# A change to a kernel

A Trainium2 kernel in raw Bass. Each change is traced through the code before it is run; then its result is given, and at the end why.

## The inputs

From the reference program:

~~~python
D_MODEL = 1024
BATCH = 1
SEQ = 512
DEPTH = 1
DEC_BATCH = 8
DEC_SEQ = 8
PAST_LEN = 4096
PAGE_SIZE = 128
HEAD_DIM = 64
N_HEADS_FOX = 8
N_HEADS_DIL = 8
DIL_PATTERNS = ((128, 1), (512, 4), (2048, 16))
N_GROUPS = len(DIL_PATTERNS)
D_FOX = N_HEADS_FOX * HEAD_DIM
D_DIL = N_HEADS_DIL * HEAD_DIM
D_FF = 4 * D_MODEL
ROPE_THETA = 10000.0
EPS = 1e-6
Q_BLOCK = 128
FORGET_BIAS_MIN = 2.0
FORGET_BIAS_MAX = 9.0
D_IN = 3 * D_FOX + N_HEADS_FOX + N_GROUPS * 3 * D_DIL + 2 * D_MODEL
kernel_name = "fox_dilated_gated_hybrid_step"
_drawn_inputs = setup_inputs
def setup_inputs(seed: int = 0) -> dict:
    key = jax.random.key(seed)
    ks = iter(jax.random.split(key, 32))
    nrm = lambda shape, scale=1.0: scale * jax.random.normal(next(ks), shape, jnp.float32)
    n_pages = PAST_LEN // PAGE_SIZE
    n_phys = -(-5 * DEC_BATCH * n_pages // 4)
    head_bias = jnp.linspace(FORGET_BIAS_MIN, FORGET_BIAS_MAX, N_HEADS_FOX, dtype=jnp.float32)
    inp = {}
    inp['x_prompt'] = nrm((BATCH, SEQ, D_MODEL))
    inp['x_sample'] = nrm((DEC_BATCH, DEC_SEQ, D_MODEL))
    inp['cache_fox_k'] = nrm((DEPTH, n_phys, PAGE_SIZE, N_HEADS_FOX, HEAD_DIM))
    inp['cache_fox_v'] = nrm((DEPTH, n_phys, PAGE_SIZE, N_HEADS_FOX, HEAD_DIM))
    inp['cache_fox_logf'] = jax.nn.log_sigmoid(head_bias + nrm((DEPTH, n_phys, PAGE_SIZE, N_HEADS_FOX), 0.5))
    for g, (w, _r) in enumerate(DIL_PATTERNS):
        inp['cache_win%d_kv' % (g + 1)] = nrm((DEPTH, DEC_BATCH, min(w, PAST_LEN), 2, N_HEADS_DIL, HEAD_DIM))
    inp['page_table'] = jax.random.permutation(next(ks), n_phys)[: DEC_BATCH * n_pages].reshape(
        DEC_BATCH, n_pages).astype(jnp.int32)
    inp['norm1_g'] = 1.0 + nrm((DEPTH, D_MODEL), 0.05)
    inp['w_in'] = nrm((DEPTH, D_MODEL, D_IN), D_MODEL ** -0.5)
    inp['b_forget'] = head_bias + nrm((DEPTH, N_HEADS_FOX), 0.1)
    inp['qn_fox_g'] = 1.0 + nrm((DEPTH, HEAD_DIM), 0.05)
    inp['kn_fox_g'] = 1.0 + nrm((DEPTH, HEAD_DIM), 0.05)
    inp['qn_dil_g'] = 1.0 + nrm((DEPTH, N_GROUPS, HEAD_DIM), 0.05)
    inp['kn_dil_g'] = 1.0 + nrm((DEPTH, N_GROUPS, HEAD_DIM), 0.05)
    inp['w_branch_a'] = nrm((DEPTH, D_FOX, D_MODEL), D_FOX ** -0.5)
    inp['w_branch_b'] = nrm((DEPTH, D_DIL, D_MODEL), D_DIL ** -0.5)
    inp['w_out'] = nrm((DEPTH, D_MODEL, D_MODEL), D_MODEL ** -0.5)
    inp['norm2_g'] = 1.0 + nrm((DEPTH, D_MODEL), 0.05)
    inp['w_up'] = nrm((DEPTH, D_MODEL, D_FF), D_MODEL ** -0.5)
    inp['w_down'] = nrm((DEPTH, D_FF, D_MODEL), D_FF ** -0.5)
    return inp
def setup_inputs(seed=0):
    import zlib
    import numpy as np
    out = dict(_drawn_inputs(seed))
    spreads = {}
    factors = {'qn_fox_g': 8.0, 'qn_dil_g': 8.0}
    for name, (base, spread) in spreads.items():
        noise = np.random.default_rng([zlib.crc32(name.encode()), seed]).standard_normal(out[name].shape)
        drawn = base * np.exp(spread * noise) if base else spread * noise
        out[name] = __import__('jax').numpy.asarray(drawn.astype(out[name].dtype))
    for name, factor in factors.items():
        out[name] = (out[name] * factor).astype(out[name].dtype)
    return out
~~~

## The kernel

This version passes the check below. Parts that the changes do not touch are left out, as marked.

~~~python
from contextlib import ExitStack
import numpy as np
import concourse.bass as bass
from concourse import mybir
F32 = mybir.dt.float32
F32R = mybir.dt.float32r
I32 = mybir.dt.int32
ALU = mybir.AluOpType
ACT = mybir.ActivationFunctionType
AX = mybir.AxisListType
P = 128
D_MODEL = 1024
SEQ = 512
DEC_BATCH = 8
DEC_SEQ = 8
# ... lines 16 to 18 left out
HEADS = 8
HEAD_DIM = 64
D_HEADS = HEADS * HEAD_DIM
PAIRS = HEADS // 2
DIL = ((128, 1), (512, 4), (2048, 16))
SETS = 1 + len(DIL)
# ... lines 25 to 28 left out
KT = D_MODEL // P
N_SAMPLE = DEC_BATCH * DEC_SEQ
N_TOK = SEQ + N_SAMPLE
# ... lines 32 to 35 left out
Q_TILES = SEQ // P
# ... lines 37 to 48 left out
RESIDUES = DIL[1][1]
NATURAL_SETS = 2
# ... lines 51 to 61 left out
def project_tokens(nc, a, sem, ident, qk_raw, k_raw, pages, early_in):
    with ExitStack() as ctx:
        def sb(name, shape, dt=F32):
            return ctx.enter_context(nc.sbuf_tensor(name, shape, dt))
# ... lines 66 to 150 left out
        def slab_source(n):
            if n < N_SLABS:
                s, j = n // 6, n % 6
                col = s * 3 * D_HEADS + (HEADS if s else 0) + (j // 2) * D_HEADS
                rows = w_in[(j % 2) * 512:(j % 2) * 512 + 512, col:col + D_HEADS]
# ... lines 156 to 171 left out
        def _(sp):
# ... lines 173 to 222 left out
            def copy_windows(b):
                for g in (0, 1):
                    keep = DIL[g][0] - DEC_SEQ
# ... lines 226 to 458 left out
        def _(ve):
# ... lines 460 to 542 left out
            with ve.Fori(0, SETS) as s:
                for c in range(2):
                    scale = (float(HEAD_DIM) ** -0.5, 1.0)[c]
# ... lines 546 to 587 left out
        def _(pe):
# ... lines 589 to 650 left out
            def half_chunk(s, c, half):
                slot = half
                first = s == 0 and c == 0 and half == 0
# ... lines 654 to 705 left out
FOX, WIN = 0, 1
# ... lines 707 to 711 left out
WIN_NEW = len(DIL) * DEC_SEQ
# ... lines 713 to 717 left out
NEW_VALUES_AT = (9, 11)
# ... lines 719 to 757 left out
        for behind, stage in stages:
# ... lines 759 to 770 left out
def straight(runs, length, *stages):
    for n in range(runs * length + max(behind for behind, _ in stages)):
        for behind, stage in stages:
            at, i = divmod(n - behind, length)
            if 0 <= at < runs:
                stage(at, i)
# ... lines 777 to 780 left out
def raw_part(of_keys, s):
    return 2 * of_keys + (s < NATURAL_SETS)
# ... lines 783 to 789 left out
def load_group(nc, sp, a, what, raw, slots, pages, held_pages, b, i):
# ... lines 791 to 804 left out
    rows = a["windows"][w][0, bass.ds(b, 1)].rearrange("a (m r) k h d -> m (a r) k (h d)", r=DIL[w][1])
    sp.dma_start(raw[:, i % RAW_RING, 0:tiles, :], rows[:, at:at + tiles, 0 if what == "K" else 1, :]).then_inc(slots[i % RAW_RING], 16)
def attend_sample(nc, a, sem, ident, o_t, qk_raw, ahead, k_raw, pages, early_in):
    with ExitStack() as ctx:
        def sb(name, shape, dt=F32):
            return ctx.enter_context(nc.sbuf_tensor(name, shape, dt))
# ... lines 811 to 852 left out
        o_ps = ps("o_ps", [P, 512])
# ... lines 854 to 937 left out
        def _(gp):
# ... lines 939 to 941 left out
            def lay_queries(kind, b):
                sets = slice(0, 1) if kind == FOX else slice(1, SETS)
                view = q_st[:, sets, :].rearrange("p s (q n) -> p s q n", n=144)
                for hh in range(2):
                    rows = slice(64 * hh, 64 * hh + 64)
# ... lines 947 to 965 left out
            def values_lo(b, i):
                slot, tiles = i % VV_RING, group_tiles(i)
                if isinstance(b, int) and b == 0 and i == 0:
                    gp.wait_ge(vs_stored, 16 * 2 * SETS)
                if not late_values(b, i):
                    done(gp, v_hi, group_index(b, i))
                    gp.tensor_tensor(vv_lo[:, slot, 0:tiles, :], v_raw[:, i % RAW_RING, 0:tiles, :], vv_hi[:, slot, 0:tiles, :].bitcast(F32),
                                     ALU.subtract).then_inc(v_lo, 1)
                if i in NEW_VALUES_AT:
                    done(gp, v_summed, group_index(b, LAST) - PER_BATCH)
                    gp.wait_ge(new_zeroed, 3)
                    hold(gp)
                    kind, first, count = ((FOX, 0, DEC_SEQ), (WIN, DEC_SEQ, WIN_NEW))[NEW_VALUES_AT.index(i)]
                    rows = a["vn_s"][b].rearrange("c r d -> r c d").bitcast(F32R)
                    gp.dma_start(vn[0:count, :, kind, :], rows[first:first + count]).then_inc(vn_in, 16)
# ... lines 981 to 989 left out
            gp.tensor_tensor(kn_lo[:], kn_raw, kn_hi[:].bitcast(F32), ALU.subtract).then_inc(parts_lo, 1)
# ... lines 991 to 994 left out
            def first_pair(j):
                def stage(b, i):
                    if b == DEC_BATCH - 1 and i == LAST:
                        piece_lo(gp, ahead, 0, j)
# ... lines 999 to 1001 left out
        def _(act):
# ... lines 1003 to 1005 left out
            for dst, src in ((qn_hi, qn_raw), (kn_hi, kn_raw)):
                act.activation(dst[:], src, ACT.Copy).then_inc(parts_hi, 1)
            def load_bias(b, i):
# ... lines 1009 to 1013 left out
                rows = a["sfx_s"][bass.ds(b, 1), :, :, cols].rearrange("a h c n -> (a h c) n").unsqueeze(1)
# ... lines 1015 to 1020 left out
            def out_low(b, i):
# ... lines 1022 to 1029 left out
                act.activation(o_low[:], o_ps[HT:2 * HT, :], ACT.Copy, scale=r_den[HT:2 * HT, kind:kind + 1]).then_inc(o_low_done, 1)
            def exponentials(b, i):
# ... lines 1032 to 1037 left out
            def keys_hi(b, i):
                if isinstance(b, int) and b == 0 and i == 6:
                    act.wait_ge(sample_v_in, 16)
                    act.activation(vs_hi, vs_raw, ACT.Copy).then_inc(vs_hi_done, 1)
# ... lines 1042 to 1049 left out
                act.activation(kt_hi[:, slot, :, 0:n], ktp[:, i % 2, :, 0:n], ACT.Copy).then_inc(k_hi, 1)
            def values_hi(b, i):
                slot, tiles = i % VV_RING, group_tiles(i)
                if isinstance(b, int) and b == 0 and i == 0:
                    act.wait_ge(vs_stored, 16 * 2 * SETS)
                arrived(act, v_in, b, i)
                done(act, v_summed, group_index(b, i) - VV_RING)
                act.activation(vv_hi[:, slot, 0:tiles, :], v_raw[:, i % RAW_RING, 0:tiles, :], ACT.Copy).then_inc(v_hi, 1)
            def first_pair(j):
                def stage(b, i):
                    if b < DEC_BATCH - 1 or i < LAST:
                        return
                    if j == 0:
                        done(act, s_done, group_index(b, LAST))
                    piece_hi(act, ahead, j)
# ... lines 1065 to 1068 left out
        def _(ve):
# ... lines 1070 to 1073 left out
            ve.tensor_tensor(qn_lo[:], qn_raw, qn_hi[:].bitcast(F32), ALU.subtract).then_inc(parts_lo, 1)
            def keys_lo(b, i):
                slot, n = i % KT_RING, group_tiles(i) * P
                done(ve, k_hi, group_index(b, i))
                ve.tensor_tensor(kt_lo[:, slot, :, 0:n], ktp[:, i % 2, :, 0:n], kt_hi[:, slot, :, 0:n].bitcast(F32),
                                 ALU.subtract).then_inc(k_lo, 1)
# ... lines 1080 to 1110 left out
            def scores_sum(b, i):
# ... lines 1112 to 1122 left out
                for at, lo, hi, part in lots:
                    last = ve.tensor_tensor_reduce(out=scores[kind][:, at:at + hi - lo], in0=s_ps[0:HT, i % S_RING, lo:hi], in1=s_tmp[:, i % 2, lo:hi],
                                                   scale=1.0, scalar=-3.0e38, op0=ALU.add, op1=ALU.max, accum_out=mx_parts[:, part:part + 1])
                last.then_inc(s_done, 1)
            def probs_lo(b, i):
# ... lines 1128 to 1132 left out
                ve.tensor_tensor(pt[:, slot, 0:tiles, 1, :], pt_ps[:, 0:tiles * HT].rearrange("p (i n) -> p i n", n=HT),
                                 pt[:, slot, 0:tiles, 0, :].bitcast(F32), ALU.subtract).then_inc(p_lo, 1)
            def values_lo(b, i):
                if not late_values(b, i):
                    return
                slot, tiles = i % VV_RING, group_tiles(i)
                done(ve, v_hi, group_index(b, i))
                ve.tensor_tensor(vv_lo[:, slot, 0:tiles, :], v_raw[:, i % RAW_RING, 0:tiles, :], vv_hi[:, slot, 0:tiles, :].bitcast(F32),
                                 ALU.subtract).then_inc(v_lo_late, 1)
# ... lines 1142 to 1150 left out
            def denominator(b, i):
# ... lines 1152 to 1157 left out
                for rows in (slice(0, HT), slice(HT, 2 * HT)):
                    ve.reciprocal(r_den[rows, kind:kind + 1], den[:, kind:kind + 1]).then_inc(r_den_done, 1)
# ... lines 1160 to 1172 left out
            def out_diagonal(b, i):
# ... lines 1174 to 1178 left out
                for hh in range(2):
                    rows = slice(64 * hh, 64 * hh + 64)
# ... lines 1181 to 1190 left out
        def _(pe):
            for s in (k_turned, k_scored, p_turned, v_summed):
                pe.sem_inc(s, PER_BATCH)
            def turn_probs(b, i):
# ... lines 1195 to 1205 left out
                if group_last(i):
                    n, rows = tiles * P, new_rows(i)
# ... lines 1208 to 1256 left out
SPREAD, NEAR, FAR = 0, 1, 2
FOX_TILES = Q_TILES * (Q_TILES + 1) // 2
GROUPS = ((SPREAD, (0, 1)), (SPREAD, (2, 3)), (NEAR, (2, 3)), (NEAR, (0, 1)), (FAR, (3,)), (FAR, (2,)), (FAR, (0, 1)))
STEPS = len(GROUPS)
S_BANKS, T_BANKS, STATS = 3, 2, 3
FIRST_SLOT = (0, 2 * Q_TILES, 4 * Q_TILES - 1)
P_SLOTS = FIRST_SLOT[FAR] + FOX_TILES + 3
SPREAD_JOBS, NEAR_JOBS, FAR_JOBS = ((0,), (1,), (2, 3)), ((0, 2), (1, 3)), ((0, 1), (2, 3))
SPREAD_BEHIND, NEAR_BEHIND, FAR_BEHIND = (6, 7, 9), (10, 11), (12, 13)
KEEP_BEHIND, EXP_P_BEHIND, TURN_BEHIND, LOW_BEHIND = 1, 2, 4, 5
PART_ORDER = (2, 3, 1, 0)
PIECES = ((0, 2), (0, 3), (None, 2), (None, 3), (0, 1), (None, 1), (0, 0), (None, 0), (1, 2), (1, 3), (1, 1), (1, 0))
PIECE_STEP = (0, 0, 1, 1, 2, 4, 5, 7, 3, 4, 5, 7)
# ... lines 1270 to 1275 left out
PIECES_BEHIND, FIRST_PIECES_BEHIND = 8, 16
# ... lines 1277 to 1282 left out
HI_OF = {None: "k_hi", 0: "q_hi", 1: "upper_hi"}
def raw_cols(ahead, hh, s):
    rows = slice(0, P) if hh is None else slice(64 * hh, 64 * hh + 64)
    return ahead["raw"][rows, 1 if hh is None else 0, s * SEQ:(s + 1) * SEQ]
def part_of(ahead, p, part, hh, s):
    return ahead["k"][p % 2][:, part, s] if hh is None else ahead["q"][64 * hh:64 * hh + 64, part, hh, s]
def clear_part(ve, ahead, n):
    hh, sets = n // 2, slice(0, NATURAL_SETS) if n % 2 else slice(NATURAL_SETS, SETS)
    ve.memset(ahead["q"][64 - 64 * hh:128 - 64 * hh, :, hh, sets].bitcast(F32), 0.0).then_inc(ahead["zeroed"], 1)
def piece_hi(act, ahead, j):
    hh, s = PIECES[j]
    act.wait_ge(ahead["raw_in"][raw_part(hh is None, s)], 16)
    act.activation(part_of(ahead, 0, 0, hh, s), raw_cols(ahead, hh, s), ACT.Copy).then_inc(ahead[HI_OF[hh]], 1)
def piece_lo(eng, ahead, p, j):
    hh, s = PIECES[j]
    eng.wait_ge(ahead[HI_OF[hh]], sum(h == hh for h, _ in PIECES) * p + sum(h == hh for h, _ in PIECES[:j + 1]))
    done = ahead["upper_lo" if hh == 1 else "part_lo"]
    eng.tensor_tensor(part_of(ahead, p, 1, hh, s), raw_cols(ahead, hh, s), part_of(ahead, p, 0, hh, s).bitcast(F32), ALU.subtract).then_inc(done, 1)
def unit_tiles(kind, n):
    if kind == SPREAD:
# ... lines 1303 to 1307 left out
def unit_cols(i, n):
    kind, units = GROUPS[i]
    first = sum(len(unit_tiles(kind, m)) for m in units if units.index(m) < units.index(n)) * P
    return slice(first, first + len(unit_tiles(kind, n)) * P)
# ... lines 1312 to 1314 left out
def early_prompt(nc, raw_at, qk_raw):
# ... lines 1316 to 1322 left out
    ahead = dict(raw=qk_raw, share_last=at("share_last3", [P, 3, SEQ], F32, offset=tail_at),
                 spread_last=at("spread_last3", [P, SEQ], F32, offset=tail_at + 4 * 3 * SEQ),
                 rows_last=at("rows_last3", [P, P], F32, offset=tail_at + 4 * 4 * SEQ), q=at("q_parts3", [P, 2, 2, SETS, SEQ], F32R, offset=q_at),
                 k=[at(f"k_parts3{n}", [P, 2, SETS, SEQ], F32R, offset=(k_at, small_at + SMALL_ROOM)[n]) for n in range(2)],
                 masks=at("masks3", [P, 4 * P], F32, offset=small_at),
                 bias=at("bias3", [P, 2, FOX_TILES * P], F32, offset=small_at + 4 * (4 * P)))
    for name in ("q_hi", "k_hi", "part_lo", "upper_hi", "upper_lo", "zeroed", "masks_in", "shares_sent", "share_in"):
        ahead[name] = nc.alloc_semaphore(f"ahead_{name}")
    for name, count in (("raw_in", 4), ("bias_in", 2)):
        ahead[name] = [nc.alloc_semaphore(f"ahead_{name}{n}") for n in range(count)]
    return ahead
def by_residue(x):
    return x.rearrange("p (m r) -> p r m", r=RESIDUES)
def by_part(x):
    return x.rearrange("p (r m) -> p r m", r=RESIDUES)
# ... lines 1338 to 1340 left out
def attend_prompt(nc, a, sem, ident, o_t, ahead, o_all, w_raw, slab_loaded, lead):
    with ExitStack() as ctx:
        def sb(name, shape, dt=F32):
            return ctx.enter_context(nc.sbuf_tensor(name, shape, dt))
        def ps(name, shape):
            return ctx.enter_context(nc.psum_tensor(name, shape, F32))
        base = nc.sbuf_base
        share = sb("share3", [P, 3, SEQ])
        o_spread = sb("o_spread3", [P, 2, SEQ])
        stat = sb("stat3", [P, STATS, 3, 2, Q_TILES])
# ... lines 1351 to 1357 stand in the diff
        sb("query_room3", [P, 2, 2, SETS, SEQ])
        v_hi = sb("v_hi3", [P, V_RING, Q_TILES, P], F32R)
        v_lo = sb("v_lo3", [P, V_RING, Q_TILES, P], F32R)
        sb("key_room3", [P, (GAP + SMALL_ROOM) // 4 + 2 * 2 * SETS * SEQ])
        v_raw = w_raw[:, 1].rearrange("p (s t n) -> p s t n", s=SETS, t=Q_TILES)
        probs = sb("probs3", [P, sum(group_cols(i) for i in range(STEPS))])
        pt_hi = sb("pt_hi3", [P, P_SLOTS, P], F32R)
        pt_lo = sb("pt_lo3", [P, P_SLOTS, P], F32R)
        q, k, masks, bias = (ahead[n] for n in ("q", "k", "masks", "bias"))
        raw_in, q_hi, k_hi, part_lo, upper_lo, zeroed, masks_in, bias_in = (ahead[n] for n in ("raw_in", "q_hi", "k_hi", "part_lo", "upper_lo", "zeroed", "masks_in", "bias_in"))
# ... lines 1368 to 1371 left out
        o_ps = ps("o_ps3", [P, 3, 512])
        v_in, v_hi_done, v_lo_done, held = sem("values_in3"), sem("v_hi_done3"), sem("v_lo_done3"), sem("held3")
        sample_kept, lead_hi, lead_w = sem("sample_kept3"), sem("lead_hi3"), sem("lead_w3")
        scored, kept, exp_done, turned, turned_hi, turned_lo = (
            sem(n) for n in ("scored3", "kept3", "exp_done3", "turned3", "turned_hi3", "turned_lo3"))
        weighed = [sem(f"weighed3{n}") for n in range(3)]
        copied = [sem(f"copied3{n}") for n in range(3)]
        diag_done, far_inverted = sem("diag_done3"), sem("far_inverted3")
# ... lines 1380 to 1387 stand in the diff
        def after(eng, s, count):
            if count > 0:
                eng.wait_ge(s, count)
        def rows_of(h):
            return slice(64 * (h % 2), 64 * (h % 2) + 64)
        def spread_of(p):
            return ahead["spread_last"][:] if p == PAIRS - 1 else o_spread[:, p % 2, :]
# ... lines 1395 to 1398 left out
        def turned_parts(i):
# ... lines 1400 to 1403 left out
            first = FIRST_SLOT[kind] + (2 * units[0] if kind == SPREAD else max(0, 2 * units[0] - 1))
            return [(slice(0, count * P), slice(first, first + count))]
        block = ctx.enter_context(nc.Block())
        @block.sync
        def _(sp):
# ... lines 1409 to 1433 left out
            def bias_ahead(h, i):
                if i == 0 and h + 2 < HEADS:
                    sp.wait_ge(kept, STEPS * (h + 1))
                    hold(sp)
                    load_bias_of(sp, a, ahead, h + 2)
            def send_near(h, i):
                if i == 0:
                    sp.wait_ge(near_kept, h + 1)
                    sp.dma_start(a["stat_s"][h].rearrange("c (q p) -> (c q) p", p=P), near_rows[0:NEAR_ROWS, h % 2, :]).then_inc(near_sent, 16)
# ... lines 1443 to 1448 stand in the diff
            def send_shares(h, i):
                if i == 0:
                    sp.wait_ge(shares_kept, h + 1)
                    sp.dma_start(a["share_s"][h].rearrange("c (r m) -> (c r) m", m=P), rows_out(h)).then_inc(shares_sent, 16)
            def take_shares(h, i):
                if i == 0 and h < HEADS - 1:
                    sp.wait_ge(shares_sent, 16 * (h + 1))
                    after(sp, scaled, h // 2)
# ... lines 1457 to 1462 left out
            straight(HEADS, STEPS, (1, raw_keys_ahead), (4, raw_queries_ahead), (6, values_ahead), (8, bias_ahead), (9, send_near), (10, take_near),
# ... lines 1464 to 1467 left out
        def _(gp):
            def pieces_lo(j):
                def stage(h, i):
                    p = h // 2 + 1
                    if i == 0 and h % 2 == 0 and p < PAIRS:
                        piece_lo(gp, ahead, p, j)
                        if j in PARTNER:
                            n = PARTNER.index(j)
                            gp.wait_ge(part_lo, LOWER_PIECES * p + j + 1)
                            piece_lo(gp, ahead, p, LOWER_PIECES + n)
                            gp.wait_ge(upper_lo, UPPER_PIECES * p + n + 1)
                return PIECES_BEHIND + PIECE_STEP[j] + 1, stage
            def values_lo(w, first):
                def stage(h, i):
                    p = 0 if first else h // 2 + 1
                    if i == 0 and h % 2 == 0 and p < PAIRS and not (first and h):
                        gp.wait_ge(v_hi_done, SETS * p + w + 1)
                        gp.tensor_tensor(v_lo[:, v_slot(p, w)], v_raw[:, w], v_hi[:, v_slot(p, w)].bitcast(F32), ALU.subtract).then_inc(v_lo_done, 1)
                return (FIRST_V_AT if first else V_AT)[w] + 1, stage
            def mask_diagonals(h, i):
                if i:
                    return
                tiles = bias[:, h % 2, :].rearrange("p (t n) -> p t n", n=P)
                causal = masks[:, 0:P].unsqueeze(1).to_broadcast([P, 2, P])
                gp.wait_ge(bias_in[h % 2], 16 * (h // 2 + 1))
# ... lines 1493 to 1506 stand in the diff
                gp.wait_ge(gap_exp, h + 1)
                gp.tensor_tensor(parts[:, 0, :], gap[:, 0, :], near_stat[:, h % STATS, 1, :], ALU.mult)
                gp.tensor_tensor(parts[:, 1, :], gap[:, 1, :], stat[:, h % STATS, SPREAD, 1, :], ALU.mult).then_inc(parts_done, 1)
                gp.wait_ge(parts_done, h + 1)
                gp.tensor_tensor(whole[:], parts[:, 0, :], parts[:, 1, :], ALU.add).then_inc(whole_done, 1)
            def divide(h, i):
                if i:
                    return
                gp.wait_ge(whole_inverted, h + 1)
                after(gp, shares_turned, h - 1)
                gp.tensor_tensor(shares[:, h % 2, 1:3, :], gap[:], r_whole[:].unsqueeze(1).to_broadcast([P, 2, RESIDUES]), ALU.mult).then_inc(shares_done, 1)
            def scale(h, i):
# ... lines 1519 to 1522 left out
                gp.wait_ge(copied[SPREAD], h + 1)
                x, near, far = by_part(o_spread[:, p % 2, :]), by_residue(o_all[:, PAIRS + p, 0:SEQ]), o_all[:, p, 0:SEQ]
                gp.tensor_tensor(x, x, by_part(share[:, 2, :]), ALU.mult)
                gp.wait_ge(copied[NEAR], h + 1)
                gp.tensor_tensor(near, near, by_part(share[:, 1, :]), ALU.mult).then_inc(scaled_apart, 1)
                gp.wait_ge(scaled_apart, p + 1)
                gp.tensor_tensor(near, near, x, ALU.add)
                gp.wait_ge(copied[FAR], h + 1)
                gp.tensor_tensor(far, far, share[:, 0, :], ALU.mult).then_inc(scaled, 1)
            def weights_lo(h, i):
                if h == HEADS - 1 and i == 0:
                    gp.wait_ge(lead_w, 1)
                    gp.tensor_tensor(w0_lo[:], w_raw[:, 0], w0_hi[:].bitcast(F32), ALU.subtract)
# ... lines 1536 to 1542 stand in the diff
                kind, units = GROUPS[i]
                act.wait_ge(kept, STEPS * h + i + 1)
                if kind == FAR:
                    after(act, far_inverted, h + 1 - STATS)
                for n in units:
                    x, (least_of, sum_of) = probs[:, prob_cols(i, n)], (stat[:, h % STATS, kind, c, n:n + 1] for c in range(2))
                    last = act.activation(x, x, ACT.Exp, scale=-1.0, bias=least_of, accum_out=sum_of)
                last.then_inc(exp_done, 1)
            def turns_hi(h, i):
                kind = GROUPS[i][0]
                jobs = len((SPREAD_JOBS, NEAR_JOBS, FAR_JOBS)[kind])
                after(act, weighed[kind], jobs * h - (1 if kind == SPREAD and i == 0 else 0))
                act.wait_ge(turned, STEPS * h + i + 1)
                for cols, places in turned_parts(i):
                    last = act.activation(pt_hi[:, places, :], t_ps[:, (STEPS * h + i) % T_BANKS, cols].rearrange("p (k n) -> p k n", n=P), ACT.Copy)
                last.then_inc(turned_hi, 1)
            def first_hi(j):
                def stage(h, i):
                    if h == 0 and i == 0:
                        piece_hi(act, ahead, j)
                return FIRST_PIECE_STEP[j - LOWER_PIECES], stage
            def pieces_hi(j):
                def stage(h, i):
                    p, (hh, s) = h // 2 + 1, PIECES[j]
                    if i or h % 2 or p == PAIRS:
                        return
                    act.wait_ge(raw_in[raw_part(hh is None, s)], 16 * (p + 1))
                    if hh is None:
                        after(act, scored, 2 * STEPS * (p - 1))
                    else:
                        act.wait_ge(scored, STEPS * (2 * p - 2 + hh) + {2: 2, 3: 2, 1: 4, 0: STEPS}[s])
                    act.activation(part_of(ahead, p, 0, hh, s), raw_cols(ahead, hh, s), ACT.Copy).then_inc(ahead[HI_OF[hh]], 1)
                return PIECES_BEHIND + PIECE_STEP[j], stage
            def values_hi(w, first):
                def stage(h, i):
                    p = 0 if first else h // 2 + 1
                    if i == 0 and h % 2 == 0 and p < PAIRS and not (first and h):
                        act.wait_ge(v_in, 16 * SETS * (p + 1))
                        old_pair, old = divmod(SETS * p + w - V_RING, SETS)
                        if old_pair >= 0:
                            kind = (SPREAD, SPREAD, NEAR, FAR)[old]
                            act.wait_ge(weighed[kind], len((SPREAD_JOBS, NEAR_JOBS, FAR_JOBS)[kind]) * 2 * (old_pair + 1))
                        act.activation(v_hi[:, v_slot(p, w)], v_raw[:, w], ACT.Copy).then_inc(v_hi_done, 1)
# ... lines 1586 to 1600 stand in the diff
                    act.wait_ge(part_lo, LOWER_PIECES * PAIRS)
                    act.wait_ge(upper_lo, UPPER_PIECES * PAIRS)
                    act.activation(w0_hi[:], w_raw[:, 0], ACT.Copy).then_inc(lead_w, 1)
            def split_lead(h, i):
                if h < HEADS - 1 or i < STEPS - 1:
                    return
                act.wait_ge(scored, STEPS * HEADS)
                act.wait_ge(sample_kept, 1)
                act.wait_ge(scaled, PAIRS - 1)
                for kind in (FOX, WIN):
# ... lines 1611 to 1618 stand in the diff
            def keep(h, i):
                at, (kind, units) = STEPS * h + i, GROUPS[i]
                if at == 0:
                    ve.wait_ge(masks_in, 16)
                if i == 0:
                    after(ve, shares_done, h + 1 - STATS)
                if i == STEPS - 3:
                    ve.wait_ge(diag_done, h + 1)
                if h:
                    ve.wait_ge(turned, at - STEPS + 1)
                ve.wait_ge(scored, at + 1)
                hold(ve)
                for n in units:
# ... lines 1632 to 1635 left out
                    else:
                        added = masks[:, 0:2 * P] if kind == SPREAD else masks[:, 4 * P - wide:4 * P]
                    last = ve.tensor_tensor_reduce(out=probs[:, prob_cols(i, n)], in0=s_ps[:, at % S_BANKS, cols], in1=added,
                                                   scale=-1.0, scalar=3.0e38, op0=ALU.add, op1=ALU.min, accum_out=stat[:, h % STATS, kind, 0, n:n + 1])
                last.then_inc(kept, 1)
            def clear_rest(n):
                def stage(h, i):
                    if h == 0 and i == 0:
                        clear_part(ve, ahead, n + 1)
                return ZERO_STEP[n], stage
            def keep_shares(h, i):
                if i == 0:
                    ve.wait_ge(shares_turned, h + 1)
                    ve.wait_ge(turned_hi, min(STEPS * (h + 2), STEPS * HEADS))
                    after(ve, shares_sent, 16 * (h - 1))
                    ve.tensor_copy(rows_out(h), t_ps[0:SHARE_ROWS, (STEPS * (h + 2) - 1) % T_BANKS, SEQ - P:SEQ]).then_inc(shares_kept, 1)
            def turns_lo(h, i):
                at = STEPS * h + i
                ve.wait_ge(turned_hi, at + 1)
                if i == 3:
                    ve.wait_ge(near_turned, h + 1)
                    after(ve, near_sent, 16 * (h - 1))
                    ve.tensor_copy(near_rows[0:NEAR_ROWS, h % 2, :], t_ps[0:NEAR_ROWS, at % T_BANKS, SEQ - P:SEQ]).then_inc(near_kept, 1)
                for cols, places in turned_parts(i):
# ... lines 1660 to 1673 stand in the diff
                        piece_lo(ve, ahead, 0, j)
                return FIRST_PIECE_STEP[j - LOWER_PIECES] + 1, stage
            def invert_far(h, i):
                if i == 0:
# ... lines 1678 to 1692 stand in the diff
                    ve.tensor_copy(o_all[rows_of(h), PAIRS + h // 2, 0:SEQ], o_ps[rows_of(h), NEAR, :]).then_inc(copied[NEAR], 1)
            def copy_far(h, i):
# ... lines 1695 to 1701 stand in the diff
            ve.tensor_tensor(left_lo[:, part, 0:N_TOK], o_all[:, part, :], left_hi[:, part, 0:N_TOK].bitcast(F32), ALU.subtract)
        @block.tensor
        def _(pe):
            def score(h, i):
                at, p, (kind, units) = STEPS * h + i, h // 2, GROUPS[i]
                if i in (0, 2, 4):
# ... lines 1708 to 1710 left out
                after(pe, kept, at - S_BANKS + 1)
                hold(pe)
                for n in units:
                    cols = unit_cols(i, n)
                    if kind == SPREAD:
# ... lines 1716 to 1722 left out
                last.then_inc(scored, 1)
            def turn(h, i):
                at = STEPS * h + i
                pe.wait_ge(exp_done, at + 1)
                after(pe, turned_lo, at - T_BANKS + 1)
                hold(pe)
                if i == 3:
                    pe.transpose(t_ps[0:NEAR_ROWS, at % T_BANKS, SEQ - P:SEQ], stat[:, h % STATS, NEAR].rearrange("p c q -> p (c q)"), ident[:]).then_inc(near_turned, 1)
                first = prob_cols(i, GROUPS[i][1][0]).start
                for n in range(group_cols(i) // P):
                    last = pe.transpose(t_ps[:, at % T_BANKS, n * P:(n + 1) * P], probs[:, first + n * P:first + (n + 1) * P], ident[:])
                last.then_inc(turned, 1)
            def turn_shares(h, i):
                if i == 0:
                    pe.wait_ge(shares_done, h + 1)
                    pe.wait_ge(far_inverted, h + 1)
                    pe.wait_ge(turned_lo, min(STEPS * (h + 2) - T_BANKS, STEPS * HEADS))
                    pe.transpose(t_ps[0:SHARE_ROWS, (STEPS * (h + 2) - 1) % T_BANKS, SEQ - P:SEQ], shares[:, h % 2].rearrange("p c q -> p (c q)"), ident[:]).then_inc(shares_turned, 1)
            def weigh_spread(job):
                def residues(h, i):
# ... lines 1743 to 1746 left out
                    pe.wait_ge(turned_lo, STEPS * h + 1 + job // 2)
                    if job == 0:
                        after(pe, copied[SPREAD], h)
                    hold(pe)
                    for r in SPREAD_JOBS[job]:
                        for j, s in enumerate(range(NATURAL_SETS, SETS)):
                            for m, (v, x) in enumerate(((v_hi, pt_hi), (v_lo, pt_hi), (v_hi, pt_lo))):
                                last = pe.matmul(o_ps[:, SPREAD, r * P:(r + 1) * P], v[:, v_slot(p, j), r, :], x[:, FIRST_SLOT[SPREAD] + 2 * r + j, :],
                                                 start=(j == 0 and m == 0), stop=(j == 1 and m == 2))
                    last.then_inc(weighed[SPREAD], 1)
                return SPREAD_BEHIND[job], residues
            def weigh_near(job):
                def key_rows(h, i):
# ... lines 1760 to 1763 left out
                    pe.wait_ge(turned_lo, STEPS * h + 4)
                    if job == 0:
                        after(pe, copied[NEAR], h)
                    hold(pe)
                    for kt in NEAR_JOBS[job]:
                        count, first = min(2, Q_TILES - kt), FIRST_SLOT[NEAR] + 2 * kt
                        for m, (v, x) in enumerate(((v_hi, pt_hi), (v_lo, pt_hi), (v_hi, pt_lo))):
                            last = pe.matmul(o_ps[:, NEAR, kt * P:(kt + count) * P], v[:, v_slot(p, 2), kt, :], x[:, first:first + count, :],
                                             start=(kt == 0 and m == 0), stop=(kt == Q_TILES - 1 and m == 2))
                    last.then_inc(weighed[NEAR], 1)
                return NEAR_BEHIND[job], key_rows
            def weigh_far(job):
                def key_rows(h, i):
# ... lines 1777 to 1780 left out
                    pe.wait_ge(turned_lo, STEPS * (h + 1))
# ... lines 1782 to 1784 left out
                    for kt in FAR_JOBS[job]:
                        count, first = Q_TILES - kt, FIRST_SLOT[FAR] + 4 * kt
# ... lines 1787 to 1789 left out
                    last.then_inc(weighed[FAR], 1)
# ... lines 1791 to 1800 left out
def finish(nc, a, sem, ident, ahead, o_raw, w_raw, slab_loaded, lead):
    with ExitStack() as ctx:
        def sb(name, shape, dt=F32):
            return ctx.enter_context(nc.sbuf_tensor(name, shape, dt))
# ... lines 1805 to 1810 left out
        first = sb("first4", [P, 2, N_TOK])
# ... lines 1812 to 1833 left out
        win_lo, scaled_apart, scaled = sem("win_lo4"), sem("scaled_apart4"), sem("scaled4")
# ... lines 1835 to 1838 left out
        def _(sp):
# ... lines 1840 to 1856 left out
            def load_out(n):
                rows = a["w_out"][0][(n % 2) * 512:(n % 2) * 512 + 512, (n // 2) * 512:(n // 2) * 512 + 512]
# ... lines 1859 to 1876 left out
            with sp.Fori(0, FF_GROUPS) as g:
# ... lines 1878 to 1881 left out
                for i in range(4):
                    rows = a["w_down"][0][bass.ds(g * D_MODEL + (i % 2) * 512, 512), (i // 2) * 512:(i // 2) * 512 + 512]
# ... lines 1884 to 1895 left out
        def _(gp):
            gp.memset(h[N_SAMPLE:, Q_TILES, :], 0.0).then_inc(pad_zeroed, 1)
            gp.wait_ge(pad_zeroed, 1)
            def split_lo(n, slot):
                gp.wait_ge(slab_hi_done, n + 1)
                gp.tensor_tensor(w_lo[slot][:], w_raw[:, slot, :], w_hi[slot][:].bitcast(F32), ALU.subtract).then_inc(slab_lo_done, 1)
# ... lines 1902 to 1907 left out
        def _(act):
            def slab_part(n, rounds, slot):
                transfers = rounds + min(rounds, 2) if isinstance(rounds, int) else rounds + 2
                act.wait_ge(slab_loaded[slot], 16 * transfers)
                act.activation(w_hi[slot][:], w_raw[:, slot, :], ACT.Copy).then_inc(slab_hi_done, 1)
            act.sem_inc(slab_hi_done, 1)
            for kind in (FOX, WIN):
                act.wait_ge(scaled, kind + 1)
                act.activation(left_hi[:, (kind + 1) * PAIRS - 1, 0:N_TOK], o_raw[:, (kind + 1) * PAIRS - 1, :], ACT.Copy).then_inc(o_hi_done, 1)
            slab_part(1, 1, 1)
            for f in range(KT):
                act.wait_ge(gated, f + 1)
                act.activation(right_hi[:, f, 0:N_TOK], first[:, f % 2, :], ACT.Copy).then_inc(mix_hi, 1)
# ... lines 1921 to 1929 left out
            def turned_hi(t):
                r = tile_rows(t)
                for u in (2 * t, 2 * t + 1):
                    act.wait_ge(hn_turned, u + 1)
                    act.activation(left_hi[:, 4 * (u % 2):4 * (u % 2) + 4, t * P:t * P + r],
                                   acc[:, 3 + 2 * (u % 2), :].rearrange("p (k n) -> p k n", k=4)[:, :, 0:r], ACT.Copy).then_inc(hn_hi, 1)
            act.wait_ge(eps_set, 1)
            act.activation(std[:, 0:1], eps_col[:], ACT.Sqrt)
            def mean_square(t):
# ... lines 1939 to 1943 left out
                act.activation(std[:, t:t + 1], ss[:, t:t + 1], ACT.Sqrt, scale=1.0 / D_MODEL, bias=eps_col[:]).then_inc(std_done, 1)
# ... lines 1945 to 1953 left out
            for g in range(FF_GROUPS):
# ... lines 1955 to 1959 left out
                for f in range(KT):
# ... lines 1961 to 1964 left out
                    if g == 0 and f < 2:
                        act.activation(first[:, f, 0:FIRST_TOK], acc[:, b, 0:FIRST_TOK], ACT.Relu)
                        act.activation(first[:, f, FIRST_TOK:], acc[:, b + 1, 0:N_TOK - FIRST_TOK], ACT.Relu).then_inc(relu_done, 1)
                    else:
                        act.activation(by_half(first[:, f % 2, :]), acc[:, b:b + 2, 0:HALF_TOK], ACT.Relu).then_inc(relu_done, 1)
                    act.wait_ge(u_squared, 8 * g + f + 1)
                    act.activation(right_hi[:, f, 0:N_TOK], second[:, f % 2, :], ACT.Copy).then_inc(u_hi, 1)
# ... lines 1972 to 1976 left out
        def _(ve):
# ... lines 1978 to 1982 left out
            ve.tensor_tensor(left_lo[:, part, 0:N_TOK], o_raw[:, part, :], left_hi[:, part, 0:N_TOK].bitcast(F32), ALU.subtract).then_inc(win_lo, 1)
            share, x = ahead["share_last"], by_part(ahead["spread_last"][:])
            far, near = o_raw[:, PAIRS - 1, 0:SEQ], by_residue(o_raw[:, KT - 1, 0:SEQ])
            ve.wait_ge(ahead["share_in"], 16 * HEADS)
            ve.tensor_tensor(far, far, share[:, 0, :], ALU.mult).then_inc(scaled, 1)
            ve.tensor_tensor(x, x, by_part(share[:, 2, :]), ALU.mult)
            ve.tensor_tensor(near, near, by_part(share[:, 1, :]), ALU.mult).then_inc(scaled_apart, 1)
            ve.wait_ge(scaled_apart, 1)
            ve.tensor_tensor(near, near, x, ALU.add).then_inc(scaled, 1)
            for kind in (FOX, WIN):
                last_pair = (kind + 1) * PAIRS - 1
                ve.wait_ge(o_hi_done, kind + 1)
                ve.tensor_tensor(left_lo[:, last_pair, 0:N_TOK], o_raw[:, last_pair, :], left_hi[:, last_pair, 0:N_TOK].bitcast(F32), ALU.subtract).then_inc(o_lo_done, 1)
            for f in range(KT):
# ... lines 1997 to 2005 left out
                ve.tensor_tensor(first[:, f % 2, :], first[:, f % 2, :], second[:, f % 2, :], ALU.add).then_inc(gated, 1)
                ve.wait_ge(mix_hi, f + 1)
                mixed_lo(f, first).then_inc(mix_lo, 1)
# ... lines 2009 to 2018 left out
            def turned_lo(t):
                r = tile_rows(t)
                for u in (2 * t, 2 * t + 1):
                    ve.wait_ge(hn_hi, u + 1)
                    part = (slice(None), slice(4 * (u % 2), 4 * (u % 2) + 4), slice(t * P, t * P + r))
                    ve.tensor_tensor(left_lo[part], acc[:, 3 + 2 * (u % 2), :].rearrange("p (k n) -> p k n", k=4)[:, :, 0:r],
                                     left_hi[part].bitcast(F32), ALU.subtract).then_inc(hn_lo, 1)
# ... lines 2026 to 2056 left out
            with ve.Fori(0, FF_GROUPS) as g:
                for f in range(KT):
                    ve.wait_ge(relu_done, 8 * g + f + 3)
                    ve.wait_ge(u_lo, 8 * g + f + 1)
                    ve.tensor_tensor(second[:, f % 2, :], first[:, f % 2, :], first[:, f % 2, :], ALU.mult).then_inc(u_squared, 1)
# ... lines 2062 to 2231 left out
def build(nc, aps, scratch_kind=None):
# ... lines 2233 to 2238 left out
    with nc.sbuf_tensor("ident", [P, P], F32) as ident:
        raw_at = nc.sbuf_base
        with nc.cleanup_on_exit(), nc.sbuf_tensor("qk_raw3", [P, 2, SETS * SEQ], F32) as qk_raw, nc.sbuf_tensor("o_t", [P, 2, PAIRS, N_SAMPLE], F32) as o_t:
# ... lines 2242 to 2251 left out
            with nc.sbuf_tensor("o_all", [P, KT, N_TOK], F32) as o_all, nc.sbuf_tensor("w_raw4", [P, 2, SLAB], F32) as w_raw:
# ... lines 2253 to 2274 left out
~~~

## The check

Each version is built for the chip and then run in the instruction-level simulator with its race detector on. The run must end, and the outputs must be finite and agree with the reference within bounds. A version can fail by a data race, a semaphore race, a deadlock, NaN or inf, wrong values, a read of memory that it has not written, or a refusal by the build. The simulator fills memory that was never written with NaN and refuses most reads of bytes that still belong to an earlier tile.

## Change 1, to the kernel above

~~~diff
--- before.py
+++ after.py
@@ -1351,7 +1351,7 @@
         near_stat = sb("near_stat3", [P, STATS, 2, RESIDUES])
         near_rows = sb("near_rows3", [P, 2, P])
         share_rows = sb("share_rows3", [P, 2, P])
-        least, whole, r_whole = (sb(n, [P, RESIDUES]) for n in ("least3", "whole3", "r_whole3"))
+        apart, whole, r_whole = (sb(n, [P, RESIDUES]) for n in ("apart3", "whole3", "r_whole3"))
         gap, parts = (sb(n, [P, 2, RESIDUES]) for n in ("gap3", "parts3"))
         shares = sb("shares3", [P, 2, 3, RESIDUES])
         sb("below_queries3", [P, (base + LEFT_ROOM - nc.sbuf_base) // 4])
@@ -1380,8 +1380,8 @@
         shares_sent, share_in = ahead["shares_sent"], ahead["share_in"]
         near_turned, near_kept, near_sent, near_in, shares_turned, shares_kept = (
             sem(n) for n in ("near_turned3", "near_kept3", "near_sent3", "near_in3", "shares_turned3", "shares_kept3"))
-        least_done, gap_done, gap_exp, parts_done, whole_done, whole_inverted, shares_done = (
-            sem(n) for n in ("least_done3", "gap_done3", "gap_exp3", "parts_done3", "whole_done3", "whole_inverted3", "shares_done3"))
+        apart_done, gap_sides, gap_exp, parts_done, whole_done, whole_inverted, shares_done = (
+            sem(n) for n in ("apart_done3", "gap_sides3", "gap_exp3", "parts_done3", "whole_done3", "whole_inverted3", "shares_done3"))
         scaled_apart, scaled = sem("scaled_apart3"), sem("scaled3")
         def hold(eng):
             eng.sem_inc(held, 1)
@@ -1443,6 +1443,7 @@
             def take_near(h, i):
                 if i == 0:
                     sp.wait_ge(near_sent, 16 * (h + 1))
+                    after(sp, apart_done, h)
                     after(sp, shares_done, h + 1 - STATS)
                     hold(sp)
                     sp.dma_start(near_stat[:, h % STATS], a["stat_s"][h].rearrange("c (m r) -> m c r", r=RESIDUES)).then_inc(near_in, 16)
@@ -1493,14 +1494,12 @@
                 for part in (slice(0, 3, 2), slice(5, 10, 4)):
                     last = gp.tensor_tensor(tiles[:, part], tiles[:, part], causal, ALU.add)
                 last.then_inc(diag_done, 1)
-            def gaps(h, i):
+            def differ(h, i):
                 if i:
                     return
-                near, spread = near_stat[:, h % STATS, 0, :], stat[:, h % STATS, SPREAD, 0, :]
-                gp.wait_ge(least_done, h + 1)
-                after(gp, shares_done, h)
-                gp.tensor_tensor(gap[:, 0, :], least[:], near, ALU.subtract)
-                gp.tensor_tensor(gap[:, 1, :], least[:], spread, ALU.subtract).then_inc(gap_done, 1)
+                gp.wait_ge(near_in, 16 * (h + 1))
+                after(gp, gap_sides, h)
+                gp.tensor_tensor(apart[:], near_stat[:, h % STATS, 0, :], stat[:, h % STATS, SPREAD, 0, :], ALU.subtract).then_inc(apart_done, 1)
             def weights(h, i):
                 if i:
                     return
@@ -1536,7 +1535,7 @@
             gp.wait_ge(masks_in, 16)
             gp.tensor_copy(o_all[:, :, SEQ:N_TOK], o_t[:].rearrange("p k q n -> p (k q) n")).then_inc(sample_kept, 1)
             straight(HEADS, STEPS, (3, mask_diagonals), *(pieces_lo(j) for j in range(LOWER_PIECES)),
-                     *(values_lo(w, first) for w in range(SETS) for first in (True, False)), (13, gaps), (14, weights), (15, divide), (23, scale), (7, weights_lo))
+                     *(values_lo(w, first) for w in range(SETS) for first in (True, False)), (13, differ), (14, weights), (15, divide), (23, scale), (7, weights_lo))
         @block.scalar
         def _(act):
             def exponentials(h, i):
@@ -1586,15 +1585,12 @@
                 return (FIRST_V_AT if first else V_AT)[w], stage
             def gap_exponentials(h, i):
                 if i == 0:
-                    act.wait_ge(gap_done, h + 1)
-                    act.activation(gap[:], gap[:], ACT.Exp).then_inc(gap_exp, 1)
-            def copy_spread(h, i):
-                if i:
-                    return
-                p, rows = h // 2, rows_of(h)
-                after(act, scaled, p - 1)
-                act.wait_ge(weighed[SPREAD], len(SPREAD_JOBS) * (h + 1))
-                act.activation(spread_of(p)[rows], o_ps[rows, SPREAD, :], ACT.Copy).then_inc(copied[SPREAD], 1)
+                    act.wait_ge(apart_done, h + 1)
+                    after(act, shares_done, h)
+                    act.activation(gap[:, 0, :], apart[:], ACT.Relu)
+                    act.activation(gap[:, 1, :], apart[:], ACT.Relu, scale=-1.0).then_inc(gap_sides, 1)
+                    act.wait_ge(gap_sides, h + 1)
+                    act.activation(gap[:], gap[:], ACT.Exp, scale=-1.0).then_inc(gap_exp, 1)
             def split_weights(h, i):
                 if h == HEADS - 1 and i == 0:
                     act.wait_ge(slab_loaded[0], 32)
@@ -1611,8 +1607,8 @@
                     part = slice(kind * PAIRS, (kind + 1) * PAIRS - 1)
                     act.activation(left_hi[:, part, 0:N_TOK], o_all[:, part, :], ACT.Copy).then_inc(lead_hi, 1)
             straight(HEADS, STEPS, *(first_hi(j) for j in range(LOWER_PIECES, len(PIECES))),
-                     (EXP_P_BEHIND, exponentials), (TURN_BEHIND, turns_hi), (14, gap_exponentials), (10, copy_spread),
-                     *(pieces_hi(j) for j in range(len(PIECES)) if PIECES[j][0] is None), *(values_hi(w, first) for w in range(SETS) for first in (True, False)),
+                     (EXP_P_BEHIND, exponentials), (TURN_BEHIND, turns_hi), (14, gap_exponentials),
+                     *(pieces_hi(j) for j in range(len(PIECES))), *(values_hi(w, first) for w in range(SETS) for first in (True, False)),
                      (6, split_weights), (TURN_BEHIND + 5, split_lead))
         @block.vector
         def _(ve):
@@ -1660,14 +1656,6 @@
                     last = ve.tensor_tensor(pt_lo[:, places, :], t_ps[:, at % T_BANKS, cols].rearrange("p (k n) -> p k n", n=P),
                                             pt_hi[:, places, :].bitcast(F32), ALU.subtract)
                 last.then_inc(turned_lo, 1)
-            def queries_hi(j):
-                def stage(h, i):
-                    p, (hh, s) = h // 2 + 1, PIECES[j]
-                    if i == 0 and h % 2 == 0 and p < PAIRS:
-                        ve.wait_ge(raw_in[raw_part(0, s)], 16 * (p + 1))
-                        ve.wait_ge(scored, STEPS * (2 * p - 2 + hh) + {2: 2, 3: 2, 1: 4, 0: STEPS}[s])
-                        ve.tensor_copy(part_of(ahead, p, 0, hh, s), raw_cols(ahead, hh, s)).then_inc(ahead[HI_OF[hh]], 1)
-                return PIECES_BEHIND + PIECE_STEP[j], stage
             def first_upper_lo(j):
                 def stage(h, i):
                     if h == 0 and i == 0:
@@ -1678,15 +1666,15 @@
                     ve.wait_ge(exp_done, STEPS * (h + 1))
                     after(ve, shares_turned, h - 1)
                     ve.reciprocal(shares[:, h % 2, 0, :], stat[:, h % STATS, FAR, 1, :]).then_inc(far_inverted, 1)
-            def least_of_both(h, i):
-                if i == 0:
-                    ve.wait_ge(near_in, 16 * (h + 1))
-                    after(ve, gap_done, h)
-                    ve.tensor_tensor(least[:], near_stat[:, h % STATS, 0, :], stat[:, h % STATS, SPREAD, 0, :], ALU.min).then_inc(least_done, 1)
             def invert_whole(h, i):
                 if i == 0:
                     ve.wait_ge(whole_done, h + 1)
                     ve.reciprocal(r_whole[:], whole[:]).then_inc(whole_inverted, 1)
+            def copy_spread(h, i):
+                if i == 0:
+                    after(ve, scaled, h // 2 - 1)
+                    ve.wait_ge(weighed[SPREAD], len(SPREAD_JOBS) * (h + 1))
+                    ve.tensor_copy(spread_of(h // 2)[rows_of(h)], o_ps[rows_of(h), SPREAD, :]).then_inc(copied[SPREAD], 1)
             def copy_near(h, i):
                 if i == 0:
                     ve.wait_ge(weighed[NEAR], len(NEAR_JOBS) * (h + 1))
@@ -1695,7 +1683,7 @@
                 if i == 0:
                     ve.wait_ge(weighed[FAR], len(FAR_JOBS) * (h + 1))
                     ve.tensor_copy(o_all[rows_of(h), h // 2, 0:SEQ], o_ps[rows_of(h), FAR, :]).then_inc(copied[FAR], 1)
-            straight(HEADS, STEPS, *(clear_rest(n) for n in range(3)), (KEEP_BEHIND, keep), (18, keep_shares), (LOW_BEHIND, turns_lo), (9, invert_far), (12, least_of_both), (15, invert_whole), (12, copy_near), (14, copy_far), *(queries_hi(j) for j in range(len(PIECES)) if PIECES[j][0] is not None),
+            straight(HEADS, STEPS, *(clear_rest(n) for n in range(3)), (KEEP_BEHIND, keep), (18, keep_shares), (LOW_BEHIND, turns_lo), (9, invert_far), (15, invert_whole), (10, copy_spread), (12, copy_near), (14, copy_far),
                      *(first_upper_lo(j) for j in range(LOWER_PIECES, len(PIECES))))
             part = slice(FOX * PAIRS, (FOX + 1) * PAIRS - 1)
             ve.wait_ge(lead_hi, 1)
~~~

### Trace

1. The diff in order.
 - Buffer `least` [P, 4] becomes `apart`, same shape.
 - `least_done`, `gap_done` become `apart_done`, `gap_sides`.
 - SP `take_near` gains `after(sp, apart_done, h)`.
 - Pool `gaps` becomes `differ` at 13: one subtract into `apart`.
 - ACT `gap_exponentials` becomes two Relus and an Exp. ACT loses `copy_spread` and takes all of `pieces_hi`.
 - VE loses `queries_hi` and `least_of_both`, and gains `copy_spread` at 10.

2. Algebra. `keep` stores least = min of the negated scores. With near = N and spread = S, the old exponents were min(N,S)-N and min(N,S)-S. The new `gap[:, 0]` is relu(N-S), and Exp with scale=-1 gives exp(min(0,S-N)), the same. `gap[:, 1]` is relu(-(N-S)), giving exp(min(0,N-S)), the same. For N=3, S=5: apart=-2, sides 0 and 2, exponentials 1 and e^-2; the old form gave 3-3=0 and 3-5=-2. Both exponents are at most zero, so there is no overflow. The Trainium skill's ScalarE page puts relu in every table set, beside exp.

3. Does Pool read `near_stat` and `stat` after their writes? `differ` waits `near_in` 16*(h+1). That DMA waited `near_sent`, whose source waited `near_kept`, whose copy waited `near_turned`. The transpose followed `exp_done` for (h,3), which followed `kept` 7h+4. SPREAD minima are kept at indices 7h and 7h+1, so both operands are complete. Slot h%3 is overwritten by `keep(h+3)` or `take_near(h+3)` only after `shares_done` h+1, meaning divide(h), which follows differ(h).

4. Can two `near_in` DMAs mix their increments, now that VE no longer waits there? Formerly VE passed least_of_both(h) at 7h+12 before it kept near rows of h+1 at 7h+15. Now DMA h is issued only after `apart_done` h, so differ(h-1) has already passed its wait on 16*h. For h=1 the value needed is 1, from differ(0); for h=7 it is 7. One DMA at a time feeds each threshold.

5. `apart` has one buffer. differ(h) waits `gap_sides` h, incremented by the second Relu of h-1. The first Relu carries no increment; ACT's queue is strict FIFO by the Trainium skill's PSUM page, and loops such as `exponentials` likewise signal only on their last activation. The RAW on `gap` within ACT is covered by `act.wait_ge(gap_sides, h + 1)` before Exp. Its increment for `gap[:, 1]` follows the first Relu in the same queue.

6. Is `gap` overwritten while Pool reads it? Readers of round h-1 are `weights` and `divide`, and `divide` increments `shares_done`. ACT has `after(act, shares_done, h)`: h=0 none, h=1 needs 1, h=7 needs 7. `weights` waits `gap_exp` h+1 before reading. `whole`, `parts` and `r_whole` keep their chain.

7. Hang through these waits? Positions: take_near(h) 7h+10, differ(h-1) 7h+6, gap_exponentials(h) 7h+14, divide(h-1) 7h+8, invert_whole(h-1) 7h+8. Each wait points at a smaller or equal position. Equal ones: weights(h) and gap_exponentials(h), both at 7h+14, where Pool waits on ACT while ACT needs only differ(h) at 7h+13. No cycle.

8. ACT takes the query pieces. `raw_in[raw_part(hh is None, s)]` with hh=0 or 1 gives raw_part(False, s), the same semaphore as `raw_part(0, s)`. The branch waits `scored` 7*(2p-2+hh)+{2,2,4,7}, identical to the removed waits.
 - p=1, hh=0, s=2: ACT at 8 needs scored 2, PE at 1.
 - p=1, hh=0, s=0: ACT at 13 needs 7, PE at 6.
 - p=1, hh=1, s=0: ACT at 15 needs 14, PE at 13.
 - p=3, hh=1, s=0: ACT at 28+15=43 needs 42, PE at 41.
 PE at 7h+13 needs VE `keep` of earlier indices and ACT exponentials from earlier trips. Nothing there needs the ACT instruction being held.

9. Counter order. `q_hi` pieces are j=0,1,4,6 at steps 0,0,2,5; `k_hi` pieces 2,3,5,7 at 1,1,4,7; `upper_hi` pieces 8..11 at 3,4,5,7. All ascend, so `piece_lo`'s prefix counts name the right piece. Pool reads one position later, or for piece 8 at the same one.

10. Are old query parts still being read? PE readers are covered by `scored`. Lo readers of the earlier pair must finish before PE scores them; PE's waits on them and SP's refill waits are in lines left out, unchanged, and both lo counters depend on the hi copies as before. The zeroed halves are other rows, `64 - 64*hh`, so ACT does not touch them. ACT writing an F32R output of F32 input is what `piece_hi` already does.

11. VE `copy_spread`. `o_ps[rows, SPREAD, :]` is read after `weighed[SPREAD]` 3(h+1). PE's job 0 of the next head waits `copied[SPREAD]` h+1 before rewriting that bank, so no PSUM bank collision. Rows 64.. map to rows 64... One PSUM input, SBUF fp32 output: legal for VectorE.
 The target slot p%2: p=2 waits scaled 1 (pair 0 scaled), p=3 goes to `spread_last`. Pool `scale` waits `copied[SPREAD]` h+1 before reading.

12. Can VE, blocked at 7h+10, stop its own supplier? PE job 2 of weigh_spread stands at 7h+9. Before it PE `score` at 7h+9 needs kept 7h+7, VE at 7h+7. The `turn` lag is not printed; TURN_BEHIND 4 puts it at 4, so index 7h+5 needs turned_lo 7h+4, VE index 7h+3 at 7h+8. All precede VE 7h+10. weigh_near and weigh_far of h-1 at 7h+3 to 7h+6 need copies of h-2, at 7h-2 and 7h.
 The `scaled` wait: copy_spread(4) at 38 needs scale(1) at 30; copy_spread(6) at 52 needs scale(3) at 44. Pool at those positions needs VE only at 29 and 43 or earlier. `V_AT` and the `take_shares` position are left out; the slack is about eight positions.

13. Waits leaving with removed blocks: VE's `near_in` only guarded `least`. `near_rows` reuse still waits `near_sent`. ACT's copy of spread is not needed by `split_lead`, which waits `scored`, `sample_kept` and `scaled` itself. Space does not change.

14. Weighing. The riskiest new access is the `near_stat` and `stat` read in `differ`, with its DMA threshold. It closes by `gp.wait_ge(near_in, 16 * (h + 1))` together with `after(sp, apart_done, h)`. The leftover risk is a cycle through positions left out, which has slack. The forecast is a pass.

Verdict before the run: it passes the check (chance of passing: 90 in 100).

### Result

The version passed the check. It also gave the right result on a Trainium2 chip.

## Why change 1 passed

A near version failed with a semaphore race:

~~~text
SemaphoreRace: SP (I-20140) increments semaphore 151:near_in3 from 32 to 48 and is not ordered after Pool (I-20306)'s wait for it >= 32, which can be met by SP (I-20116) (incremented it to 32) and also by this update: on hardware the wait may pass after either.
~~~

From that version to this one:

~~~diff
--- before.py
+++ after.py
@@ -1444,4 +1444,5 @@
                 if i == 0:
                     sp.wait_ge(near_sent, 16 * (h + 1))
+                    after(sp, apart_done, h)
                     after(sp, shares_done, h + 1 - STATS)
                     hold(sp)
~~~

The place most easily broken is the count on `near_in`, which every head's `near_stat` load raises by 16. `differ` waits on `16 * (h + 1)`, so the load of h must be ordered after the wait of h-1, or after the increments that this wait counts. The added `after(sp, apart_done, h)` orders it after the wait: the h-th `apart_done` comes from differ(h-1), behind its wait.

The near version lacks only that line. The message names SP's increment from 32 to 48, the load of h=2, against Pool's wait for at least 32, which is differ(1). There `after(sp, shares_done, h + 1 - STATS)` asks for 0 and falls away, and `near_sent` comes from the sending side, so nothing ordered the load after that wait or after the increments it counts.

The old kernel had the order through VE. `least_of_both(h)` waited on `near_in` at 7h+12, before VE could copy the near rows of h+1 at 7h+15. Moving the wait to Pool removed that order.

The rule behind the message: an increment must be ordered after a wait that it could also meet, or after the increments that the wait counts. The Trainium skill's DMA page gives the danger on the chip: increments of a later DMA in flight can fill an earlier one's count. The near version on a chip: not run. The changed version was correct there.

The trace in hindsight. The forecast was right. Step 4 decided it: it gives both the old order through VE and the new wait. Step 13 is false where it says "VE's `near_in` only guarded `least`". The removed wait also kept the next load behind it, as step 4 had shown at 7h+12 against 7h+15. Step 7 is incomplete: `divide(h)` and `invert_whole(h)` also share a position, 7h+15, and ACT at 7h+14 needs `shares_done` h from divide(h-1) at 7h+8 besides differ(h). Neither closes a cycle, since `invert_whole(h)` waits on `weights(h)` at 7h+14. Steps 8 and 12 assume PE positions for `score` and `turn` that are not printed; step 12 also leaves open `V_AT` and the place of `take_shares`. Step 9's "Pool reads one position later" rests, for the upper pieces, on the unprinted `PARTNER`. Step 10 leaves PE waits and refill waits to left-out lines. The pass settles these doubts about cycles and reuse in the simulator, and the chip result was right too.

To carry over. When a wait on a DMA's cumulative semaphore moves to another engine, check what the old engine's program order held back, and that the next DMA on that semaphore is issued only after the moved wait has passed, or after the increments that this wait counts.
